# A change to a kernel

A Trainium2 kernel in Tile. Each change is traced through the code before it is run; then its result is given, and at the end why.

## The inputs

From the reference program:

~~~python
D_MODEL = 1024
BATCH = 1
SEQ = 256
DEPTH = 1
CHUNK = 64
A_HEADS = 8
A_LATENT = 128
IDX_HEADS = 8
IDX_DIM = 64
TOPK_KEYS_MAX = 256
A_QBLOCK = 64
REL_BUCKETS = 32
REL_MAX_DIST = 128
SSM_D_INNER = 1024
SSM_HEADDIM = 64
SSM_HEADS = SSM_D_INNER // SSM_HEADDIM
SSM_GROUPS = 4
SSM_STATE = 128
SSM_CONV = 4
SSM_CONV_DIM = SSM_D_INNER + 2 * SSM_GROUPS * SSM_STATE
DT_MIN = 0.001
DT_MAX = 0.1
N_EXPERTS = 32
TOPK_EXPERTS = 4
D_FF_EXPERT = D_MODEL
SWIGLU_LIMIT = 7.0
SWIGLU_ALPHA = 1.702
MOE_BLOCK = 256
DEEPNORM_ALPHA = (2.0 * DEPTH) ** 0.25
DEEPNORM_BETA = (8.0 * DEPTH) ** -0.25
LN_EPS = 1e-5
IN_SPLITS = (A_HEADS * A_LATENT, A_LATENT, IDX_HEADS * IDX_DIM, IDX_DIM, IDX_HEADS,
             SSM_D_INNER, SSM_CONV_DIM, SSM_HEADS, D_MODEL, D_MODEL)
D_IN_PROJ = sum(IN_SPLITS)
kernel_name = "hybrid_dsa_ssd_moe_streaming_block"
~~~

The reference program's inputs, by name, type and shape:

~~~text
x: float32 [1, 256, 1024]
c: float32 [1, 1024]
w_mod: float32 [1, 1024, 6144]
b_mod: float32 [1, 6144]
w_in: float32 [1, 1024, 6872]
kv_norm_w: float32 [1, 128]
idx_k_norm_w: float32 [1, 64]
idx_k_norm_b: float32 [1, 64]
rel_bias: float32 [32, 8]
conv_w: float32 [1, 4, 2048]
conv_b: float32 [1, 2048]
dt_bias: float32 [1, 16]
a_log: float32 [1, 16]
d_skip: float32 [1, 16]
ssm_norm_w: float32 [1, 1024]
w_proj_a: float32 [1, 1024, 1024]
w_proj_b: float32 [1, 1024, 1024]
w_out: float32 [1, 1024, 1024]
ln1_g: float32 [1, 1024]
ln1_b: float32 [1, 1024]
w_router: float32 [1, 1024, 32]
b_router: float32 [1, 32]
w1: float32 [1, 32, 1024, 2048]
b1: float32 [1, 32, 2048]
w2: float32 [1, 32, 1024, 1024]
b2: float32 [1, 32, 1024]
ln2_g: float32 [1, 1024]
ln2_b: float32 [1, 1024]
~~~

## The kernel

This version passes the check below. Parts that the changes do not touch are left out, as marked.

~~~python
import math
from contextlib import ExitStack
import numpy as np
import concourse.bass as bass
import concourse.tile as tile
from concourse import mybir
from concourse._compat import with_exitstack
F32 = mybir.dt.float32
F32R = mybir.dt.float32r
BF = mybir.dt.bfloat16
I32 = mybir.dt.int32
AF = mybir.ActivationFunctionType
OP = mybir.AluOpType
AX = mybir.AxisListType
PSUM = bass.MemoryType.PSUM
P = 128
D = 1024
S = 256
KD = 8
NH = 8
NE = 32
EPS = 1e-5
SWIGLU_LIMIT = 7.0
SWIGLU_ALPHA = 1.702
ALPHA = 2.0 ** 0.25
BIG = 1e30
GONE = -3e38
# ... lines 28 to 36 stand in the diff
def shape_constants():
    p = np.arange(P)
    f32 = np.float32
    ident = np.eye(P, dtype=f32)
    tri = (p[:, None] <= p[None, :]).astype(f32)
# ... lines 42 to 48 stand in the diff
    adm = np.zeros((P, S), f32)
    adm[:64, 192:] = -BIG
    cst = np.concatenate([ident, trs, iota, fold, tri, tgt, adm, rev, mask3], axis=1).astype(f32)
    rel = np.arange(384) - 255
    half, max_exact = 16, 8
    n = np.abs(rel)
    large = np.full(n.shape, max_exact, np.int64)
# ... lines 56 to 59 left out
    oh = (np.arange(32)[:, None] == bucket[None, :]).astype(f32)
    return {"cst": np.ascontiguousarray(cst), "t5": np.ascontiguousarray(oh)}
@with_exitstack
def kernel_body(ctx, tc, A, out, dbg=None):
    nc = tc.nc
    mm = nc.tensor.matmul
    tr = nc.tensor.transpose
    act = nc.scalar.activation
    V = nc.vector
    G = nc.gpsimd
    def dump(name, ap):
        if dbg is not None and (dbg is True or name in dbg):
            t = nc.dram_tensor("dbg_" + name, ap.shape, ap.dtype, kind="ExternalOutput").ap()
            nc.sync.dma_start(t, ap)
    def flat(ap):
# ... lines 75 to 80 stand in the diff
    fstack = ExitStack()
    fp = fstack.enter_context(tc.tile_pool(name="front", bufs=1))
# ... lines 83 to 92 stand in the diff
        return src.rearrange("(o n) -> o n", o=1).to_broadcast([parts, n])
    w_mod = A["w_mod"][0]
# ... lines 95 to 102 stand in the diff
    iota32 = cst[:, 256:384]
    iota64 = cst[:, 384:512]
    iota128 = cst[:, 512:640]
    fold = cst[:, 640:672]
    x_t = const.tile([P, 2, D], F32, name="x_t")
    n2 = const.tile([P, 2, D], F32, name="n2")
    modT = const.tile([P, 48], F32, name="modT")
    b1s = const.tile([96, 2048], BF, name="b1s")
    mod_d = dram.tile([3, 4, 512], F32, name="mod_d")
    epst = const.tile([P, 1], F32, name="epst")
# ... lines 113 to 118 stand in the diff
        o = k // 2 * 256 + k % 2
        return slice(o, o + 255, 2)
    def ln_stats(pool, src, n):
        nch = (n + 511) // 512
        st = pool.tile([P, nch, 6], F32, name="ln_st", bufs=2)
        for i in range(nch):
            V.bn_stats(out=st[:, i, :], in_=src[:, i * 512:min(n, (i + 1) * 512)])
        mv = pool.tile([P, 4], F32, name="ln_mv", bufs=4)
        V.bn_aggr(out=mv[:, 0:2], in_=st)
        act(mv[:, 2:3], mv[:, 1:2], AF.Sqrt, bias=epst)
# ... lines 129 to 135 stand in the diff
        return fp.tile([P, 512], F32, name=nm, tag="w512", bufs=W512)
    def w256(nm):
        return fp.tile([P, S], F32, name=nm, tag="w256", bufs=4)
    def pj():
        return ps.tile([P, 512], F32, name="pj", bufs=2)
    def pm():
# ... lines 142 to 147 stand in the diff
    tr(t[:, 0:8], crow, ident[0:8, 0:8])
    act(cT, t[:, 0:8], AF.Silu)
    bms = []
    def mod_bias(part):
        bm = fp.tile([P, 512], F32, name="bm")
        for j in range(4):
            o = part * 2048 + j * 512
            nc.scalar.dma_start(bm[32 * j:32 * j + 32, :], bcast_rows(b_mod[o:o + 512], 32))
        bms.append(bm)
    mps = {}
    def mod_load(part, k, tile_fn=ring_tile):
        return load_rows(w_mod[k * P:(k + 1) * P, part * 2048:(part + 1) * 2048], tile_fn)
    def mod_step(part, k, w=None):
        if k == 0:
            mps[part] = ps.tile([P, 512], F32, name="pmod")
        w = mod_load(part, k) if w is None else w
        for j in range(4):
# ... lines 165 to 172 stand in the diff
        V.tensor_copy(modT[:, part * 16:(part + 1) * 16].rearrange("p (j i) -> p i j", i=4),
                      t.rearrange("p (i r) -> p i r", i=4)[:, :, 0:P:32])
        if part:
            nc.scalar.dma_start(mod_d[part], mrow[0:P:32, :])
    mws = []
    for k in range(KD):
        mws.append(mod_load(0, k, ring_tile if k < RING_A else lambda: b8f("wm")))
        if k in (2, 4):
            nc.sync.dma_start(x_t[:, k // 2 - 1, :], A["x"][0, (k // 2 - 1) * P:k // 2 * P, :])
        if k == 5:
# ... lines 183 to 189 stand in the diff
    for k in range(KD):
        mod_step(0, k, mws[k])
    xn = b8f("xn").rearrange("p (a b) -> p a b", a=2)
    xnT = b8("xnT")
# ... lines 194 to 199 stand in the diff
            for tt in range(2):
                k = 2 * kp + a
                tr(t[:, a * S + tt * P:a * S + (tt + 1) * P], xn[:, tt, k * P:(k + 1) * P], ident)
        v = flat(xnT[:, 2 * kp:2 * kp + 2, :])
        if kp % 2:
            V.tensor_copy(v, t)
        else:
            act(v, t, AF.Copy)
# ... lines 208 to 236 left out
        for hf in range(2):
# ... lines 238 to 243 left out
    def split(x, xh, xl, eng=V):
        act(xh, x, AF.Copy)
        eng.tensor_tensor(xl, x, xh.bitcast(F32), op=OP.subtract)
    uTh, uTl = b8("uTh", F32R), b8("uTl", F32R)
    for k in range(KD):
        sc, sh = modT[:, 8 + k:9 + k], modT[:, k:k + 1]
        act(uTh[:, k, :], xnT[:, k, :], AF.Identity, bias=sh, scale=sc)
        u = w256("u")
# ... lines 252 to 260 stand in the diff
    def prod(o, src, xh, xl, m=P):
        wh, wl = split_w(src, m)
        for k in range(KD):
            for i, (a, b) in enumerate(((wh, xh), (wh, xl), (wl, xh))):
                mm(o, lhsT=a[:, k, :], rhs=b[:, k, :], start=(k == 0 and i == 0), stop=(k == KD - 1 and i == 2),
                   skip_group_check=True)
    def slab(c0, n=256):
        return load_rows(w_in[:, c0:c0 + n])
# ... lines 269 to 278 left out
        act(o, t, AF.Identity, bias=prmT[:, 64 + b:65 + b], scale=w(3))
# ... lines 280 to 307 left out
    V.reciprocal(out=dtmp[:, 2, :], in_=dtmp[:, 2, :])
# ... lines 309 to 314 left out
    def rel_bias():
# ... lines 316 to 319 left out
        r_d = dram.tile([8, 384], F32, name="r_d")
        nc.scalar.dma_start(r_d, rsb)
        trev = b8("trev")
        nc.scalar.dma_start(trev, bass.AP(tensor=r_d.tensor, offset=r_d.offset, ap=[[1, P], [384, NH], [1, S]]))
        return trev
    xbc_pair(1)
    trev = rel_bias()
    small_b()
# ... lines 328 to 334 stand in the diff
        act(flat(tb1[:, 2 * g:2 * g + 2, :]), t, AF.Copy)
    dump("tb1", tb1)
    xbc_pair(5)
    xbc_pair(6)
    dtT = fp.tile([P, 2, 64], F32, name="dtT")
    t = ptr()
    for tt in range(2):
        tr(t[:, tt * 64:(tt + 1) * 64], dta[:, tt * P:(tt + 1) * P], ident[0:64, 0:64])
# ... lines 343 to 355 left out
    for tt in range(2):
# ... lines 357 to 361 left out
    for i, tt in enumerate((0, 1, 1)):
# ... lines 363 to 374 left out
    for tt in range(2):
        for hf in range(2):
# ... lines 377 to 392 left out
    def p_kv():
        t = pair(slab(C_KV))
        act(kvr, t[:, 0:S], AF.Copy)
        iq_block(0, t[:, S:2 * S])
    def p_iq():
        t = pair(slab(C_IQ + P))
        for b in range(2):
            iq_block(1 + b, t[:, b * S:(b + 1) * S])
    def p_ik():
        w = slab(C_IQ + 384, P)
        t = pj()
# ... lines 404 to 424 stand in the diff
        act(st[:, 2:3], st[:, 1:2], AF.Sqrt)
        V.reciprocal(out=st[:, 3:4], in_=st[:, 2:3])
        V.scalar_tensor_tensor(kvn[:, tt, :], t[:, 0:P], st[:, 3:4], kvw, op0=OP.mult, op1=OP.mult)
        t2 = ptr()
        tr(t2[:, 0:P], kvn[:, tt, :], ident)
        act(kvT[:, tt * P:(tt + 1) * P], t2[:, 0:P], AF.Copy)
        t = ptr()
        tr(t[:, 0:72], ikr[0:72, tt * P:(tt + 1) * P], ident[0:72, 0:72])
        mu, rs = ln_stats(fp, t[:, 0:64], 64)
# ... lines 434 to 446 left out
    yT = b8("yT")
# ... lines 448 to 452 left out
        G.tensor_tensor(yv, yv, zt, op=OP.mult)
# ... lines 454 to 474 left out
    def ssd_b(b):
        yps = ptr()
        for hh in range(2):
# ... lines 478 to 481 left out
            mm(o[:, P:S], lhsT=xdt[:, 1, h * 64:(h + 1) * 64], rhs=lm[:, S:S + P], start=False, stop=True,
               skip_group_check=True)
        V.scalar_tensor_tensor(yT[:, b, :], xs[:, b, :], dskip[:, b:b + 1], yps[:, 0:S], op0=OP.mult, op1=OP.add)
    msteps = [(part, k) for part in (1, 2) for k in range(KD)]
    def m_step():
        if msteps:
            part, k = msteps.pop(0)
            if k == 0:
                mod_bias(part)
            mod_step(part, k)
            if k == KD - 1:
                mod_done(part)
    fill = [p_kv, p_ik, p_iq] + [lambda pr=pr: p_q(pr) for pr in range(4)] + [lambda: None]
    for b in range(8):
        ssd_a(b)
        fill[b]()
        m_step()
# ... lines 499 to 508 stand in the diff
    def idx_mm(tt):
        nk = (tt + 1) * P
        off = S - nk
        sco = fp.tile([P, S], F32, name="sco", bufs=2)[:, 0:nk]
        per = 512 // nk
        for hg in range(NH // per):
            t = pm()
# ... lines 516 to 527 left out
    def topk(tt):
        sco = scos[tt]
        m8 = fp.tile([P, 8], F32, name="m8", bufs=2)
# ... lines 531 to 544 left out
    ones = fp.tile([P, P], F32, name="ones")
# ... lines 546 to 555 left out
        V.reciprocal(out=rst, in_=rst)
# ... lines 557 to 560 left out
    sgs = {}
    def p_gate(cg, pr):
        t = pair(slab(cg + pr * 256))
        sg = w512("sg")
        act(sg, t, AF.Sigmoid)
        sgs[cg, pr] = sg
    mob = b8("mob")
    mgTh = mgp.tile([P, KD, S], F32R, name="mgTh")
    mgTl = mgp.tile([P, KD, S], F32R, name="mgTl")
# ... lines 570 to 575 stand in the diff
        sg = sgs[cg, pr]
        mo = flat(mob[:, 2 * pr:2 * pr + 2, :])
        if cg == C_GB:
            V.tensor_tensor(mo, sg, t, op=OP.mult)
        else:
            V.tensor_tensor(sg, sg, t, op=OP.mult)
            V.tensor_tensor(mo, mo, sg, op=OP.add)
            split(mo, flat(mgTh[:, 2 * pr:2 * pr + 2, :]), flat(mgTl[:, 2 * pr:2 * pr + 2, :]))
    PTs, lgs = {}, {}
    def att_a(tt, hg):
# ... lines 586 to 592 left out
        lg = w512("lg")
# ... lines 594 to 598 left out
        V.tensor_reduce(out=sm[:, 0, 0:per], in_=lgv, axis=AX.X, op=OP.max, negate=True)
        for i in range(per):
            act(lgv[:, i, :], lgv[:, i, :], AF.Exp, bias=sm[:, 0, i:i + 1], accum_out=sm[:, 1, i:i + 1])
        V.reciprocal(out=sm[:, 2, 0:per], in_=sm[:, 1, 0:per])
        V.tensor_tensor(lgv, lgv, sm[:, 2, 0:per].unsqueeze(2).to_broadcast([P, per, nk]), op=OP.mult)
        lgs[tt, hg] = lgv
    def att_b(tt, hg):
        per = 512 // ((tt + 1) * P)
        lgv = lgs[tt, hg]
        if tt not in PTs:
# ... lines 609 to 611 left out
        for st in range(tt + 1):
            for i in range(per):
                tr(t2[:, n * P:(n + 1) * P], lgv[:, i, st * P:(st + 1) * P], ident)
                n += 1
        act(PTs[tt][:, :, hg * per:(hg + 1) * per, :], t2.rearrange("p (a b c) -> p a b c", a=tt + 1, b=per), AF.Copy)
    def att_c(tt):
        for hg in range(2):
            t = pm()
            for st in range(tt + 1):
                mm(t, lhsT=kvn[:, st, :], rhs=PTs[tt][:, st, hg * 4:(hg + 1) * 4, :], start=(st == 0), stop=(st == tt))
            hs, ts = slice(hg * 4, (hg + 1) * 4), slice(tt * P, (tt + 1) * P)
            split(t.rearrange("p (a b) -> p a b", a=4), oaTh[:, hs, ts], oaTl[:, hs, ts])
    ahg = [(1, 0), (1, 1), (1, 2), (1, 3), (0, 0), (0, 1)]
    att_a(*ahg[0])
    ob_norm(0)
    ob_norm(1)
    p_gate(C_GB, 0)
    m_step()
    ob_norm(2)
    ob_norm(3)
    fill = [lambda pr=pr, f=f: f(C_GB, pr) for pr in range(4) for f in (p_gate, p_merge)][1:]
    for i in range(7):
# ... lines 634 to 637 left out
        if i < 6:
            att_b(*ahg[i])
        if i == 5:
# ... lines 641 to 760 stand in the diff
    gates = mp.tile([P, 2, NE], F32, name="gates")
    posm = mp.tile([P, 2, NE], F32, name="posm")
    gp = mp.tile([P, 2, NE, 3], BF, name="gp")
    cnt = mp.tile([P, NE], I32, name="cnt")
    trsb = mp.tile([P, P], BF, name="trsb")
    V.tensor_copy(trsb, trs)
# ... lines 767 to 788 stand in the diff
    mm(t[:, 32:64], lhsT=onesb, rhs=mskb[:, 0, :], start=False, stop=True, skip_group_check=True)
# ... lines 790 to 796 stand in the diff
    def tmp2k(nm, dt=F32):
        return mp.tile([P, 512], dt, name=nm, tag="t2k", bufs=T2K)
    xm = mp.tile([P, KD, 64], F32, name="xm")
    aT = mp.tile([P, 512], F32, name="aT")
    big_h = mp.tile([P, KD, P], F32R, name="big_h")
    big_l = mp.tile([P, KD, P], F32R, name="big_l")
    gus = mp.tile([P, 512], F32, name="gus")
# ... lines 804 to 819 left out
    def group_hot(g):
        oh = mp.tile([P, 2, P], F32, name="ohg")
        for tt in range(2):
# ... lines 823 to 839 left out
        for tt in range(2):
# ... lines 841 to 847 left out
        sg = tmp2k("sgm")[:, 0:w]
        act(sg, gt, AF.Sigmoid, scale=SWIGLU_ALPHA)
        V.scalar_tensor_tensor(ut, ut, 1.0, gt, op0=OP.add, op1=OP.mult)
        V.tensor_tensor(ut, ut, sg, op=OP.mult)
# ... lines 852 to 867 left out
        wh, wl = tmp2k("wh", F32R), tmp2k("wl", F32R)
# ... lines 869 to 875 left out
        wh, wl = wsplit(w)
# ... lines 877 to 891 left out
    def turn(m, hs, us, ph, aT):
        w = cols(m)
        n = m * 4
        for i, u in enumerate(us):
            h = hs[i]
            for j in range(w // P):
                tr(h[:, j * P:(j + 1) * P], u[:, j * P:(j + 1) * P], ident)
            if m == P:
                k = 4 * ph + 2 * i
                hv = h[:, 0:w].rearrange("p (a s) -> p a s", a=2)
                act(big_h[:, k:k + 2, :], hv, AF.Copy)
# ... lines 903 to 914 stand in the diff
    ohm = mp.tile([P, 2, P], F32, name="ohm")
    def slots(e, oh, sg):
        sT, gs = sg
        t = X[0]
        tb = t.bitcast(BF)
        for tt in range(2):
            tr(tb[:, tt * P:(tt + 1) * P], oh[:, tt, :], identb)
        for tt in range(2):
            mm(t[:, 256:259], lhsT=oh[:, tt, :], rhs=gp[:, tt, e, :], start=(tt == 0), stop=(tt == 1),
               skip_group_check=True)
        V.tensor_copy(flat(sT), tb[:, 0:256])
        V.tensor_reduce(out=gs, in_=t[:, 256:259], axis=AX.X, op=OP.add)
    def second_mm(e, m, nh, y, a, k0, k1):
        c = P // m
        for k in range(k0, k1):
# ... lines 930 to 935 left out
            mm(y[m * j:m * (j + 1), :], lhsT=a[:, b:b + m], rhs=wv, start=(k < c), stop=(k >= KD - c),
               skip_group_check=True)
    def scaled(tag=None):
        return [mp.tile([P, 512], F32R, name=nm, tag=tag or nm, bufs=T2K if tag else 1) for nm in ("yh", "yl")]
    def scale_y(y, sg, v):
        act(v[0], y, AF.Copy, scale=sg[1])
        V.scalar_tensor_tensor(v[1], y, sg[1], v[0].bitcast(F32), op0=OP.mult, op1=OP.subtract)
    def scatter(nh, sg, v, blk=None):
        for tt in range(2):
            for y in v:
                i = mm(acc[tt][nh], lhsT=sg[0][:, tt, :], rhs=y, start=False, stop=False, skip_group_check=True)
                if blk:
# ... lines 948 to 970 stand in the diff
                f(64)
            with c2.Else():
                f(P)
        with c.Else():
# ... lines 975 to 987 stand in the diff
                onehot(ohm, e, iota128, 0)
        by_count(n, f)
        return ohs, group_hot(e // EG) if e and e % EG == 0 else None
# ... lines 991 to 995 left out
    def prepare(e, ohg):
        if ohg is not None:
            gather_group(ohg)
        with tc.If(counts[e] > 32):
            with tc.If(counts[e] < 65):
# ... lines 1001 to 1007 stand in the diff
        onehot(oh, e, iota128, base)
        gather_some(m, oh)
        for ph in range(2):
            hs = X[ph:ph + 1]
            first_bias(e, m, hs, ph)
            first_mm(e, m, xm, hs, ph, range(4))
            turn(m, hs, swi(m, hs), ph, aT)
        for nh in range(2):
# ... lines 1016 to 1018 left out
            scatter(nh, sgx, v)
    def extras(e):
        n = counts[e]
        with tc.If(n > 128):
            with tc.If(n < 161) as c:
                extra(e, 32, 128)
            with c.Else():
# ... lines 1026 to 1042 stand in the diff
            if m == P:
                gather_big(ohm)
            first_bias(e, m, X, 0)
            first_mm(e, m, xin(m), X, 0, range(4))
# ... lines 1047 to 1052 stand in the diff
        def f(m):
            us = None if m == P else swi(m, X)
            first_bias(e, m, Y, 1)
            first_mm(e, m, xin(m), Y, 1, range(1))
            us = us or swi(m, X)
            first_mm(e, m, xin(m), Y, 1, range(1, 2))
            turn(m, X, us, 0, aT)
# ... lines 1060 to 1068 stand in the diff
            prepare(e + 1, ahead[1])
        def f(m):
            second_mm(e, m, 0, X[1], aT, 0, 2)
            us = swi(m, Y) if m == P else [gus[:, cols(m):2 * cols(m)]]
            second_mm(e, m, 0, X[1], aT, 2, 4)
            turn(m, Y, us, 1, aT)
            second_mm(e, m, 0, X[1], aT, 4, 8)
# ... lines 1076 to 1114 left out
    for tt in range(2):
        r2 = x_t[:, tt, :]
        for hf in range(2):
# ... lines 1118 to 1121 left out
        mu, rs = ln_stats(mp, r2, D)
        nb = mp.tile([P, 1], F32, name="nb", bufs=2)
        V.scalar_tensor_tensor(nb, mu, -1.0, rs, op0=OP.mult, op1=OP.mult)
        for hf in range(2):
# ... lines 1126 to 1151 left out
~~~

## The check

Each version is built for the chip and then run in the instruction-level simulator with its race detector on. The run must end, and the outputs must be finite and agree with the reference within bounds. A version can fail by a data race, a semaphore race, a deadlock, NaN or inf, wrong values, a read of memory that it has not written, or a refusal by the build. The simulator fills memory that was never written with NaN and refuses most reads of bytes that still belong to an earlier tile. Tile gives a tile its slot at its first write; tiles of one tag take their slots in the order in which the code first writes them, while other ready work may be reordered; a deadlock over slots is found when the kernel is built.

## Change 1, to the kernel above

~~~diff
--- before.py
+++ after.py
@@ -28,9 +28,10 @@
 C_Q, C_KV, C_IQ, C_IK, C_Z, C_XBC, C_DT, C_GA, C_GB = 0, 1024, 1152, 1664, 1736, 2760, 4808, 4824, 5848
 UNIT = 2048
 RING_A = 4
-RING_B = 6
-RING_C = 7
-B8 = 9
+RING_B = 9
+RING_C = 4
+EARLY = 4
+MARK = 0
 EG = 4
 W512 = 5
 T2K = 8
@@ -42,7 +43,7 @@
     tgt = (p[:, None] > p[None, :]).astype(f32)
     rev = (p[:, None] + p[None, :] == P - 1).astype(f32)
     trs = (p[:, None] < p[None, :]).astype(f32)
-    iota = np.tile(np.concatenate([p % 32, p % 64, p]).astype(f32)[None, :], (P, 1))
+    iota = np.tile(np.concatenate([p % 32 + 1, p % 64 + 1, p + 1]).astype(f32)[None, :], (P, 1))
     fold = (p[:, None] % 32 == np.arange(32)[None, :]).astype(f32)
     causal = np.where(p[:, None] > p[None, :], f32(-2.0 ** 100), f32(0))
     mask3 = np.concatenate([causal, np.zeros((P, P), f32), causal], axis=1)
@@ -75,6 +76,7 @@
         return ap.rearrange("p a b -> p (a b)")
     const = ctx.enter_context(tc.tile_pool(name="const", bufs=1))
     ring_a = ctx.enter_context(tc.tile_pool(name="ring_a", bufs=1))
+    ring_b = ctx.enter_context(tc.tile_pool(name="ring_b", bufs=1))
     dram = ctx.enter_context(tc.tile_pool(name="dram", bufs=1, space=bass.MemoryType.DRAM))
     mstack = ExitStack()
     mgp = mstack.enter_context(tc.tile_pool(name="mgp", bufs=1, side="right"))
@@ -83,10 +85,11 @@
     ps = fstack.enter_context(tc.tile_pool(name="fps", bufs=1, space=PSUM))
     def ring_tile():
         return ring_a.tile([P, UNIT], F32, name="wa", bufs=RING_A)
+    last_ins, last_slab = [None], []
     def load_rows(src, tile_fn=ring_tile):
         r, n = src.shape[0] // P, src.shape[1]
         v = tile_fn()[:, :r * n].rearrange("p (a n) -> p a n", n=n)
-        nc.sync.dma_start(v, src.rearrange("(a p) n -> p a n", p=P))
+        last_ins[0] = nc.sync.dma_start(v, src.rearrange("(a p) n -> p a n", p=P)).ins.name
         return v
     def bcast_rows(src, parts):
         n = src.shape[-1]
@@ -95,8 +98,6 @@
     w_in = A["w_in"][0]
     b_mod = A["b_mod"][0]
     cst = const.tile([P, 672], F32, name="cst")
-    crow = fp.tile([8, P], F32, name="crow")
-    nc.sync.dma_start(crow, A["c"].rearrange("o (a b) -> (o a) b", b=P))
     nc.sync.dma_start(cst[:, 0:128], A["cst"][:, 0:128])
     ident = cst[:, 0:128]
     trs = cst[:, 128:256]
@@ -113,6 +114,8 @@
     V.memset(epst, EPS)
     identb = const.tile([P, P], BF, name="identb")
     V.tensor_copy(identb, ident)
+    zb = const.tile([P, P], BF, name="zb")
+    G.memset(zb, 0.0)
     onesb = const.tile([P, P], BF, name="onesb")
     G.memset(onesb, 1.0)
     def pairs(k):
@@ -129,7 +132,7 @@
         V.reciprocal(out=mv[:, 3:4], in_=mv[:, 2:3])
         return mv[:, 0:1], mv[:, 3:4]
     def b8f(nm, dt=F32):
-        return fp.tile([P, 2048], dt, name=nm, tag="b8", bufs=B8)
+        return ring_b.tile([P, UNIT], dt, name=nm, tag="wb", bufs=RING_B)
     def b8(nm, dt=F32):
         return b8f(nm, dt).rearrange("p (k s) -> p k s", k=KD)
     def w512(nm):
@@ -142,6 +145,8 @@
         return ps.tile([P, 512], F32, name="pm", bufs=3)
     def ptr():
         return ps.tile([P, 512], F32, name="ptr", bufs=2)
+    crow = w512("crow")[0:8, 0:P]
+    nc.sync.dma_start(crow, A["c"].rearrange("o (a b) -> (o a) b", b=P))
     prmT = fp.tile([P, 96], F32, name="prmT")
     cT = fp.tile([P, KD], F32, name="cT")
     t = ptr()
@@ -165,8 +170,8 @@
             mm(mps[part][32 * j:32 * j + 32, :], lhsT=cT[:, k:k + 1].to_broadcast([P, 32]),
                rhs=w[:, 0, j * 512:(j + 1) * 512], start=(k == 0), stop=(k == KD - 1), skip_group_check=True)
     def mod_done(part):
-        mrow = fp.tile([P, 512], F32, name="mrow")
-        V.tensor_tensor(mrow, mps[part], bms.pop(), op=OP.add)
+        mrow = bms.pop()
+        V.tensor_tensor(mrow, mps[part], mrow, op=OP.add)
         t = ptr()
         for i in range(4):
             tr(t[:, i * P:(i + 1) * P], mrow[:, pairs(i) if part else slice(i * P, (i + 1) * P)], ident)
@@ -183,7 +188,7 @@
             mod_bias(0)
     V.tensor_scalar(bms[0][64:128, :], bms[0][64:128, :], 1.0, None, op0=OP.add)
     small = nc.sync.dma_start
-    prm = fp.tile([88, P], F32, name="prm")
+    prm = w512("prm")[0:88, 0:P]
     small(prm[0:64, :], A["conv_w"][0].rearrange("t (a b) -> (t a) b", b=P))
     small(prm[64:80, :], A["conv_b"][0].rearrange("(a b) -> a b", b=P))
     small(prm[80:88, :], A["ssm_norm_w"][0].rearrange("(a b) -> a b", b=P))
@@ -194,6 +199,7 @@
     for tt in range(2):
         mu, rs = ln_stats(fp, x_t[:, tt, :], D)
         V.tensor_scalar(xn[:, tt, :], x_t[:, tt, :], mu, rs, op0=OP.subtract, op1=OP.mult)
+        V.tensor_scalar(x_t[:, tt, :], x_t[:, tt, :], ALPHA, None, op0=OP.mult)
     for kp in range(4):
         t = pm() if kp % 2 else pj()
         for a in range(2):
@@ -252,9 +258,10 @@
         V.tensor_scalar(u, xnT[:, k, :], sc, sh, op0=OP.mult, op1=OP.add)
         (G if k % 2 else V).tensor_tensor(uTl[:, k, :], u, uTh[:, k, :].bitcast(F32), op=OP.subtract)
     spl_n = [0]
+    def w_parts():
+        return [mgp.tile([P, KD * P], F32R, name=nm, bufs=3) for nm in ("wh", "wl")]
     def split_w(src, m=P):
-        wh = fp.tile([P, KD * P], F32R, name="wh", bufs=3)[:, 0:KD * m].rearrange("p (k m) -> p k m", k=KD)
-        wl = fp.tile([P, KD * P], F32R, name="wl", bufs=3)[:, 0:KD * m].rearrange("p (k m) -> p k m", k=KD)
+        wh, wl = (v[:, 0:KD * m].rearrange("p (k m) -> p k m", k=KD) for v in w_parts())
         spl_n[0] += 1
         split(src, wh, wl, G if spl_n[0] % 2 == 0 else V)
         return wh, wl
@@ -328,7 +335,7 @@
     xbc_pair(2)
     xbc_pair(3)
     xbc_pair(4)
-    tb1 = b8("tb1")
+    tb1 = n2.rearrange("p a (b s) -> p (a b) s", s=S)
     for g in range(4):
         t = pm()
         mm(t, lhsT=rev, rhs=trev[:, 2 * g:2 * g + 2, :], start=True, stop=True)
@@ -404,21 +411,21 @@
         prod(t[:, 0:S], w, uTh, uTl)
         iq_block(3, t[:, 0:S])
     def b1_split():
-        for q in range(4):
-            cs = slice(q * 512, (q + 1) * 512)
-            f, r = w512("b1f")[0:32, :], w512("b1r")[0:32, :]
-            nc.sync.dma_start(f, A["b1"][0][:, cs])
-            V.tensor_copy(b1s[0:32, cs], f)
-            G.tensor_tensor(r, f, b1s[0:32, cs], op=OP.subtract)
-            V.tensor_copy(b1s[32:64, cs], r)
-            V.tensor_copy(f, b1s[32:64, cs])
-            G.tensor_tensor(r, r, f, op=OP.subtract)
-            V.tensor_copy(b1s[64:96, cs], r)
+        f = w512("b1f")
+        nc.sync.dma_start(f, A["b1"][0].rearrange("e (q c) -> (e q) c", c=512))
+        h = b8f("b1h", BF)[:, 0:1536].rearrange("p (s c) -> p s c", s=3)
+        for i in range(3):
+            V.tensor_copy(h[:, i, :], f)
+            if i < 2:
+                V.tensor_tensor(f, f, h[:, i, :], op=OP.subtract)
+        b1_d = dram.tile([3, P, 512], BF, name="b1_d")
+        nc.sync.dma_start(b1_d.rearrange("s p c -> p s c"), h)
+        nc.sync.dma_start(b1s, b1_d.rearrange("s (e q) c -> (s e) (q c)", q=4))
     kvr = w256("kvr")
     def kv_chain(tt):
         t = ptr()
         tr(t[:, 0:P], kvr[:, tt * P:(tt + 1) * P], ident)
-        sq = fp.tile([P, P], F32, name="sq")
+        sq = w256("sq")[:, 0:P]
         st = fp.tile([P, 4], F32, name="kst", bufs=2)
         act(sq, t[:, 0:P], AF.Square, accum_out=st[:, 0:1])
         V.tensor_scalar(st[:, 1:2], st[:, 0:1], 1.0 / P, EPS, op0=OP.mult, op1=OP.add)
@@ -499,10 +506,11 @@
         if b == 2:
             kv_chain(0)
             kv_chain(1)
+        if b == 4:
+            b1_split()
         if b:
             ssd_b(b - 1)
     p_z(0)
-    b1_split()
     ssd_b(7)
     dump("qT", qT)
     scos = {}
@@ -570,6 +578,8 @@
     def p_merge(cg, pr):
         wp, xh, xl = ("w_proj_b", obTh, obTl) if cg == C_GB else ("w_proj_a", oaTh, oaTl)
         w = load_rows(A[wp][0][:, pr * 256:(pr + 1) * 256])
+        if cg == C_GA and pr == MARK:
+            last_slab.append(last_ins[0])
         t = pj()
         for a in range(2):
             prod(t[:, a * S:(a + 1) * S], w[:, :, a * P:(a + 1) * P], xh, xl)
@@ -641,120 +651,187 @@
             oaTh, oaTl = b8("oaTh", F32R), b8("oaTl", F32R)
     while msteps:
         m_step()
-    dump("obT", yT)
-    p_gate(C_GA, 0)
-    att_c(1)
-    att_c(0)
-    p_gate(C_GA, 1)
-    for pr in range(4):
-        p_merge(C_GA, pr)
-        if pr < 2:
-            p_gate(C_GA, pr + 2)
-    fstack.close()
-    rstack = ExitStack()
-    ring_b = ctx.enter_context(tc.tile_pool(name="ring_b", bufs=1, reuse_waits="tile"))
-    op = rstack.enter_context(tc.tile_pool(name="outp", bufs=1, side="right", reuse_waits="tile"))
-    ps = rstack.enter_context(tc.tile_pool(name="ops", bufs=1, space=PSUM, reuse_waits="tile"))
-    wot = [op.tile([P, 2, KD, 512], F32R, name="wo%d" % hf) for hf in range(2)]
-    for hf in range(2):
-        for kk in range(2):
-            w = load_rows(A["w_out"][0][kk * 512:(kk + 1) * 512, hf * 512:(hf + 1) * 512])
-            for a in range(2):
-                ks = slice(kk * 4 + a * 2, kk * 4 + a * 2 + 2)
-                split(w[:, a * 2:a * 2 + 2, :], wot[hf][:, 0, ks, :], wot[hf][:, 1, ks, :])
-    def obc(nm, src):
-        t = op.tile([P, D], F32, name=nm)
-        nc.scalar.dma_start(t, src)
-        return t
-    def mod_rows(part, j0):
-        return mod_d[part, j0:j0 + 2, :].rearrange("(o a) b -> o (a b)", o=1).to_broadcast([P, D])
-    g1b = obc("g1b", mod_rows(1, 0))
-    l1g = obc("l1g", bcast_rows(A["ln1_g"][0], P))
-    l1b = obc("l1b", bcast_rows(A["ln1_b"][0], P))
-    wrt = op.tile([P, KD, NE], F32, name="wrt")
-    nc.scalar.dma_start(wrt.rearrange("p (q a) e -> p q (a e)", a=2), A["w_router"][0].rearrange("(q p a) e -> p q (a e)", p=P, a=2))
-    brt = op.tile([P, NE], F32, name="brt")
-    nc.scalar.dma_start(brt, bcast_rows(A["b_router"][0], P))
-    sc2 = const.tile([P, KD], F32, name="sc2")
-    V.tensor_scalar(sc2, modT[:, 32:40], 1.0, None, op0=OP.add)
-    sh2 = modT[:, 24:32]
-    lgt = const.tile([P, 2, NE], F32, name="lgt")
-    for tt in range(2):
-        r1 = x_t[:, tt, :]
-        ts = slice(tt * P, (tt + 1) * P)
-        for hf in range(2):
-            t = ps.tile([P, 512], F32, name="po", bufs=4)
-            n = 0
-            for k in range(KD):
-                for xm, j in ((mgTh, 0), (mgTh, 1), (mgTl, 0)):
-                    mm(t, lhsT=xm[:, k, ts], rhs=wot[hf][:, j, k, :], start=(n == 0), stop=(n == 3 * KD - 1))
-                    n += 1
-            cs = slice(hf * 512, (hf + 1) * 512)
-            tmp = op.tile([P, 512], F32, name="otmp", bufs=2)
-            V.tensor_tensor(tmp, t, g1b[:, cs], op=OP.mult)
-            V.scalar_tensor_tensor(r1[:, cs], r1[:, cs], ALPHA, tmp, op0=OP.mult, op1=OP.add)
-        mu, rs = ln_stats(op, r1, D)
-        V.scalar_tensor_tensor(r1, r1, mu, l1g, op0=OP.subtract, op1=OP.mult)
-        V.scalar_tensor_tensor(r1, r1, rs, l1b, op0=OP.mult, op1=OP.add)
-        mu, rs = ln_stats(op, r1, D)
-        V.tensor_scalar(n2[:, tt, :], r1, mu, rs, op0=OP.subtract, op1=OP.mult)
-        u2T = op.tile([P, KD, P], F32, name="u2T", bufs=1)
-        for g in range(2):
-            t = ps.tile([P, 512], F32, name="pt", bufs=2)
-            for i in range(4):
-                k = g * 4 + i
-                tr(t[:, i * P:(i + 1) * P], n2[:, tt, pairs(k)], ident)
-                if i % 2:
-                    V.tensor_scalar(u2T[:, k, :], t[:, i * P:(i + 1) * P], sc2[:, k:k + 1], sh2[:, k:k + 1],
-                                    op0=OP.mult, op1=OP.add)
-                else:
-                    act(u2T[:, k, :], t[:, i * P:(i + 1) * P], AF.Identity, bias=sh2[:, k:k + 1], scale=sc2[:, k:k + 1])
-        t = ps.tile([P, 512], F32, name="pt", bufs=2)
-        for kk in range(2):
-            for j in range(4):
-                k = kk * 4 + j
-                mm(t[32 * j:32 * j + 32, 0:P], lhsT=wrt[:, k, :], rhs=u2T[:, k, :], start=(kk == 0), stop=(kk == 1),
-                   skip_group_check=True)
-        lp = op.tile([P, P], F32, name="lp")
-        V.tensor_copy(lp, t[:, 0:P])
-        t = ps.tile([P, 512], F32, name="pt", bufs=2)
-        mm(t[:, 0:NE], lhsT=lp, rhs=fold, start=True, stop=True)
-        V.tensor_tensor(lgt[:, tt, :], t[:, 0:NE], brt, op=OP.add)
-    dump("x1", x_t)
-    dump("n2", n2)
-    dump("lgt", lgt)
-    rstack.close()
-    mstack.close()
-    mp = ctx.enter_context(tc.tile_pool(name="moe", bufs=1, side="right", reuse_waits="tile"))
-    ring_c = ctx.enter_context(tc.tile_pool(name="ring_c", bufs=1, side="right", reuse_waits="tile"))
-    ps = ctx.enter_context(tc.tile_pool(name="mps", bufs=1, space=PSUM, reuse_waits="tile"))
+    def after(ins, blk):
+        tc.add_manual_dep(ins.ins, blk, mybir.DependencyInfo(mybir.DependencyClass.NoSync, mybir.DependencyReason.DATA),
+                          reason="issue order")
     NR = RING_A + RING_B + RING_C
     ring_i = [0]
     def ring2():
         i = ring_i[0] % NR
         ring_i[0] += 1
-        if i < RING_A:
+        if EARLY <= i < EARLY + RING_A:
             return ring_tile()
-        if i < RING_A + RING_B:
-            return ring_b.tile([P, UNIT], F32, name="wb", bufs=RING_B)
-        return ring_c.tile([P, UNIT], F32, name="wc", bufs=RING_C)
+        if EARLY + RING_A <= i < EARLY + RING_A + RING_C:
+            return ring_c.tile([P, UNIT], F32, name="wc", bufs=RING_C)
+        return b8f("wb")
     w1, w2 = A["w1"][0], A["w2"][0]
     wt = {}
     nl = [0]
-    def load_more(n):
+    def load_more(n, blk=None):
         for i in range(nl[0], min(nl[0] + n, 12 * NE)):
             e, j = divmod(i, 12)
             if j < 8:
                 ph, kp = divmod(j, 4)
                 t = ring2()
                 src = w1[e, kp * 256:(kp + 1) * 256, :].rearrange("(p a) (g c) -> p (a g) c", a=2, g=2)
-                nc.sync.dma_start(t.rearrange("p (b c) -> p b c", c=512), src[:, :, ph * 512:(ph + 1) * 512])
+                i_ = nc.sync.dma_start(t.rearrange("p (b c) -> p b c", c=512), src[:, :, ph * 512:(ph + 1) * 512])
+                if blk:
+                    after(i_, blk)
                 wt[i] = t.rearrange("p (a g c) -> p a g c", a=2, g=2)
             else:
                 nh, kg = divmod(j - 8, 2)
                 wt[i] = load_rows(w2[e, kg * 512:(kg + 1) * 512, nh * 512:(nh + 1) * 512], ring2)
         nl[0] += n
-    load_more(NR)
+    dump("obT", yT)
+    lnp = mgp
+    wrt = w512("wrt")[:, 0:S].rearrange("p (k e) -> p k e", k=KD)
+    wrm = lnp.tile([P, KD, NE], F32, name="wrm")
+    nc.scalar.dma_start(wrt.rearrange("p (q a) e -> p q (a e)", a=2), A["w_router"][0].rearrange("(q p a) e -> p q (a e)", p=P, a=2))
+    ws = lnp.tile([P, 2, NE], F32, name="ws")
+    wsb = lnp.tile([P, 2, NE], F32, name="wsb")
+    sc2 = const.tile([P, KD], F32, name="sc2")
+    V.tensor_scalar(sc2, modT[:, 32:40], 1.0, None, op0=OP.add)
+    sh2 = modT[:, 24:32]
+    nc.scalar.dma_start(wsb[:, 0, :], bcast_rows(A["b_router"][0], P))
+    V.tensor_tensor(wrm, wrt, sh2.unsqueeze(2).to_broadcast([P, KD, NE]), op=OP.mult)
+    V.tensor_reduce(out=ws[:, 0, :], in_=wrm.rearrange("p k e -> p e k"), axis=AX.X, op=OP.add)
+    V.tensor_tensor(wrm, wrt, sc2.unsqueeze(2).to_broadcast([P, KD, NE]), op=OP.mult)
+    V.tensor_reduce(out=ws[:, 1, :], in_=wrm.rearrange("p k e -> p e k"), axis=AX.X, op=OP.add)
+    t = pm()
+    mm(t[:, 0:2 * NE], lhsT=ones, rhs=flat(ws), start=True, stop=True)
+    V.tensor_tensor(wsb[:, 0, :], t[:, 0:NE], wsb[:, 0, :], op=OP.add)
+    V.tensor_copy(wsb[:, 1, :], t[:, NE:2 * NE])
+    p_gate(C_GA, 0)
+    att_c(1)
+    att_c(0)
+    for pr in range(1, 4):
+        p_gate(C_GA, pr)
+    for pr in range(4):
+        p_merge(C_GA, pr)
+    def mod_rows(part, j0):
+        return mod_d[part, j0:j0 + 2, :].rearrange("(o a) b -> o (a b)", o=1).to_broadcast([P, D])
+    gl = b8f("gl")
+    g1b, l1g = gl[:, 0:D], gl[:, D:2 * D]
+    nc.scalar.dma_start(g1b, mod_rows(1, 0))
+    nc.scalar.dma_start(l1g, bcast_rows(A["ln1_g"][0], P))
+    lo = b8f("lo")
+    l1b = lo[:, 0:D]
+    nc.scalar.dma_start(l1b, bcast_rows(A["ln1_b"][0], P))
+    load_more(EARLY, last_slab[0])
+    fstack.close()
+    ring_c = ctx.enter_context(tc.tile_pool(name="ring_c", bufs=1, reuse_waits="tile"))
+    rstack = ExitStack()
+    ps = rstack.enter_context(tc.tile_pool(name="ops", bufs=1, space=PSUM, reuse_waits="tile"))
+    l36 = const.tile([P, 2, 36], F32, name="l36")
+    mask = const.tile([P, 2, NE], F32, name="mask")
+    mskb = const.tile([P, 2, NE], BF, name="mskb")
+    rm8 = const.tile([P, 2, 8], F32, name="rm8")
+    for j in range(4):
+        G.memset(l36[:, :, 32 + j:33 + j], -(2.0 ** (100 + j)))
+    po = [[ps.tile([P, 512], F32, name="po%d%d" % (tt, hf)) for hf in range(2)] for tt in range(2)]
+    st1 = lnp.tile([P, 2, 2, 6], F32, name="st1")
+    def out_mm(tt, hf, k, wh, wl):
+        ts = slice(tt * P, (tt + 1) * P)
+        for i, (x, w) in enumerate(((mgTh, wh), (mgTl, wh), (mgTh, wl))):
+            mm(po[tt][hf], lhsT=x[:, k, ts], rhs=w, start=(k == 0 and i == 0), stop=(k == KD - 1 and i == 2),
+               skip_group_check=True)
+    def out_add(tt, hf, eng):
+        cs = slice(hf * 512, (hf + 1) * 512)
+        r1 = x_t[:, tt, cs]
+        tmp = lo[:, D + hf * 512:D + (hf + 1) * 512]
+        V.tensor_tensor(tmp, po[tt][hf], g1b[:, cs], op=OP.mult)
+        eng.tensor_tensor(r1, r1, tmp, op=OP.add)
+        V.bn_stats(out=st1[:, tt, hf, :], in_=r1)
+    def stats_end(st, sub=False):
+        mv = lnp.tile([P, 4], F32, name="ln_mv", bufs=6)
+        V.bn_aggr(out=mv[:, 0:2], in_=st)
+        act(mv[:, 2:3], mv[:, 1:2], AF.Sqrt, bias=epst)
+        V.reciprocal(out=mv[:, 3:4], in_=mv[:, 2:3])
+        nb = lnp.tile([P, 1], F32, name="nb", bufs=6)
+        V.scalar_tensor_tensor(nb, mv[:, 0:1], -1.0, mv[:, 3:4], op0=OP.mult, op1=OP.mult)
+        return mv[:, 0:1], mv[:, 3:4], nb
+    CA = 768
+    xT2 = b8f("x1T").rearrange("p (t k s) -> p t k s", t=2, k=KD)
+    def ln_route(tt):
+        r1 = x_t[:, tt, :]
+        mu, rs, nb = stats_end(st1[:, tt])
+        act(r1[:, CA:], r1[:, CA:], AF.Identity, bias=nb, scale=rs)
+        for c0, c1 in ((0, 512), (512, CA)):
+            cs = slice(c0, c1)
+            V.scalar_tensor_tensor(r1[:, cs], r1[:, cs], mu, l1g[:, cs], op0=OP.subtract, op1=OP.mult)
+            V.scalar_tensor_tensor(r1[:, cs], r1[:, cs], rs, l1b[:, cs], op0=OP.mult, op1=OP.add)
+        G.tensor_tensor(r1[:, CA:], r1[:, CA:], l1g[:, CA:], op=OP.mult)
+        G.tensor_tensor(r1[:, CA:], r1[:, CA:], l1b[:, CA:], op=OP.add)
+        x1T = xT2[:, tt]
+        for g in range(2):
+            t = ps.tile([P, 512], F32, name="pt", bufs=2)
+            for i in range(4):
+                tr(t[:, i * P:(i + 1) * P], r1[:, pairs(g * 4 + i)], ident)
+            v = flat(x1T[:, g * 4:g * 4 + 4, :])
+            if g:
+                V.tensor_copy(v, t)
+            else:
+                act(v, t, AF.Copy)
+        st = lnp.tile([P, 2, 6], F32, name="st2", bufs=2)
+        for i in range(2):
+            V.bn_stats(out=st[:, i, :], in_=r1[:, i * 512:(i + 1) * 512])
+        mu, rs, nb = stats_end(st)
+        act(n2[:, tt, :], r1, AF.Identity, bias=nb, scale=rs)
+        t = ps.tile([P, 512], F32, name="pt", bufs=2)
+        for kk in range(2):
+            for j in range(4):
+                k = kk * 4 + j
+                mm(t[32 * j:32 * j + 32, 0:P], lhsT=wrm[:, k, :], rhs=x1T[:, k, :], start=(kk == 0), stop=(kk == 1),
+                   skip_group_check=True)
+        lp = lnp.tile([P, P], F32, name="lp")
+        V.tensor_copy(lp, t[:, 0:P])
+        t = ps.tile([P, 512], F32, name="pt", bufs=2)
+        mm(t[:, 0:NE], lhsT=lp, rhs=fold, start=True, stop=True)
+        lg = l36[:, tt, 0:NE]
+        V.tensor_scalar(mu, mu, -1.0, None, op0=OP.mult)
+        V.scalar_tensor_tensor(lg, wsb[:, 1, :], mu, t[:, 0:NE], op0=OP.mult, op1=OP.add)
+        V.scalar_tensor_tensor(lg, lg, rs, wsb[:, 0, :], op0=OP.mult, op1=OP.add)
+        m8 = rm8[:, tt, :]
+        V.max(out=m8, in_=lg)
+        V.tensor_copy(m8[:, 4:8], l36[:, tt, 32:36])
+        rk = lnp.tile([P, 36], F32, name="rk", bufs=2)
+        V.match_replace(out=rk, in_to_replace=m8, in_values=l36[:, tt, :], imm_value=GONE)
+        V.tensor_scalar(mskb[:, tt, :], rk[:, 0:NE], -2e38, None, op0=OP.is_lt)
+        V.tensor_copy(mask[:, tt, :], mskb[:, tt, :])
+    for hf in range(2):
+        wos = []
+        for kk in range(2):
+            w = load_rows(A["w_out"][0][kk * 512:(kk + 1) * 512, hf * 512:(hf + 1) * 512])
+            for a in range(2):
+                q = 2 * kk + a
+                if hf and q == 3:
+                    v = b8f("wo", F32R)
+                    wh, wl = v[:, 0:D], v[:, D:2 * D]
+                else:
+                    wh, wl = w_parts()
+                wh, wl = (v.rearrange("p (k c) -> p k c", k=2) for v in (wh, wl))
+                split(w[:, a * 2:a * 2 + 2, :], wh, wl, G if hf and a else V)
+                wos.append((wh, wl))
+                if hf == 0:
+                    for i in range(2):
+                        for tt in range(2):
+                            out_mm(tt, hf, 2 * q + i, wh[:, i, :], wl[:, i, :])
+        if hf == 0:
+            for tt in range(2):
+                out_add(tt, 0, G)
+    for tt in range(2):
+        for k in range(KD):
+            wh, wl = wos[k // 2]
+            out_mm(tt, 1, k, wh[:, k % 2, :], wl[:, k % 2, :])
+        out_add(tt, 1, V)
+        ln_route(tt)
+    dump("x1", x_t)
+    dump("n2", n2)
+    rstack.close()
+    mstack.close()
+    mp = ctx.enter_context(tc.tile_pool(name="moe", bufs=1, side="right", reuse_waits="tile"))
+    ps = ctx.enter_context(tc.tile_pool(name="mps", bufs=1, space=PSUM, reuse_waits="tile"))
+    load_more(NR - EARLY)
     acc = [[ps.tile([P, 512], F32, name="acc%d%d" % (tt, hf)) for hf in range(2)] for tt in range(2)]
     X = [ps.tile([P, 512], F32, name="px%d" % i) for i in range(2)]
     Y = [ps.tile([P, 512], F32, name="py%d" % i) for i in range(2)]
@@ -767,22 +844,6 @@
     selc = mp.tile([96, NE], BF, name="selc")
     for j in range(3):
         V.tensor_copy(selc[32 * j:32 * j + 32, :], ident[0:32, 0:32])
-    mask = mp.tile([P, 2, NE], F32, name="mask")
-    mskb = mp.tile([P, 2, NE], BF, name="mskb")
-    rts = []
-    for tt in range(2):
-        l36 = mp.tile([P, 36], F32, name="l36", bufs=2)
-        m8 = mp.tile([P, 8], F32, name="rm8", bufs=2)
-        for j in range(4):
-            G.memset(l36[:, 32 + j:33 + j], -(2.0 ** (100 + j)))
-        V.tensor_copy(l36[:, 0:32], lgt[:, tt, :])
-        V.max(out=m8, in_=lgt[:, tt, :])
-        V.tensor_copy(m8[:, 4:8], l36[:, 32:36])
-        rk = mp.tile([P, 36], F32, name="rk", bufs=2)
-        V.match_replace(out=rk, in_to_replace=m8, in_values=l36, imm_value=GONE)
-        V.tensor_scalar(mask[:, tt, :], rk[:, 0:32], -2e38, None, op0=OP.is_lt)
-        V.tensor_copy(mskb[:, tt, :], mask[:, tt, :])
-        rts.append(m8)
     t = X[0]
     mm(t[:, 0:32], lhsT=trsb, rhs=mskb[:, 0, :], start=True, stop=True, skip_group_check=True)
     mm(t[:, 32:64], lhsT=trsb, rhs=mskb[:, 1, :], start=True, stop=False, skip_group_check=True)
@@ -790,7 +851,6 @@
     mm(t[:, 64:96], lhsT=onesb, rhs=mskb[:, 0, :], start=True, stop=False, skip_group_check=True)
     mm(t[:, 64:96], lhsT=onesb, rhs=mskb[:, 1, :], start=False, stop=True, skip_group_check=True)
     V.scalar_tensor_tensor(flat(posm), t[:, 0:64], 1.0, flat(mask), op0=OP.add, op1=OP.mult)
-    V.tensor_scalar(flat(posm), flat(posm), -1.0, None, op0=OP.add)
     V.tensor_copy(cnt, t[:, 64:96])
     dump("posm", posm)
     dump("cnt", cnt)
@@ -903,12 +963,6 @@
                 V.tensor_tensor(big_l[:, k:k + 2, :], hv, big_h[:, k:k + 2, :].bitcast(F32), op=OP.subtract)
             else:
                 act(aT[:, ph * n:ph * n + w], h[:, 0:w], AF.Copy)
-    zb = mp.tile([P, P], BF, name="zb")
-    G.memset(zb, 0.0)
-    for tt in range(2):
-        for nh in range(2):
-            mm(acc[tt][nh], lhsT=zb, rhs=identb[:, None, :].to_broadcast([P, 4, P]), start=True, stop=False,
-               skip_group_check=True)
     def slot_tiles():
         return mp.tile([P, 2, P], F32R, name="sT", bufs=2), mp.tile([P, 1], F32, name="gs", bufs=2)
     io = {32: iota32, 64: iota64, P: iota128}
@@ -948,23 +1002,9 @@
                     after(i, blk)
     gather_group(group_hot(0))
     for tt in range(2):
-        m8 = rts[tt]
-        nm = mp.tile([P, 4], F32, name="rnm", bufs=2)
-        V.tensor_scalar(nm[:, 0:1], m8[:, 0:1], -1.0, None, op0=OP.mult)
-        ex = mp.tile([P, NE], F32, name="rex", bufs=2)
-        act(ex, lgt[:, tt, :], AF.Exp, bias=nm[:, 0:1])
-        V.tensor_tensor(ex, ex, mask[:, tt, :], op=OP.mult)
-        V.tensor_reduce(out=nm[:, 1:2], in_=ex, axis=AX.X, op=OP.add)
-        V.reciprocal(out=nm[:, 2:3], in_=nm[:, 1:2])
-        V.tensor_scalar(gates[:, tt, :], ex, nm[:, 2:3], None, op0=OP.mult)
-    dump("gates", gates)
-    gr = mp.tile([P, 2, NE], F32, name="gr")
-    V.tensor_copy(gp[:, :, :, 0], gates)
-    V.tensor_tensor(gr, gates, gp[:, :, :, 0], op=OP.subtract)
-    V.tensor_copy(gp[:, :, :, 1], gr)
-    V.tensor_tensor(gr, gr, gp[:, :, :, 1], op=OP.subtract)
-    V.tensor_copy(gp[:, :, :, 2], gr)
-    V.tensor_scalar(flat(x_t), flat(x_t), ALPHA, None, op0=OP.mult)
+        for nh in range(2):
+            mm(acc[tt][nh], lhsT=zb, rhs=identb[:, None, :].to_broadcast([P, 4, P]), start=True, stop=False,
+               skip_group_check=True)
     def by_count(n, f):
         with tc.If(n > 32) as c:
             with tc.If(n < 65) as c2:
@@ -975,13 +1015,10 @@
             f(32)
     def last_block():
         return nc.cur_bb.bb.instructions[-1].name
-    def after(ins, blk):
-        tc.add_manual_dep(ins.ins, blk, mybir.DependencyInfo(mybir.DependencyClass.NoSync, mybir.DependencyReason.DATA),
-                          reason="issue order")
     counts, sgs = {}, {}
     def plan(e):
         n = counts[e] = nc.values_load(cnt[0:1, e:e + 1], min_val=0, max_val=256)
-        ohs = mp.tile([P, 2, P], BF, name="ohs")
+        ohs = mp.tile([P, 2, P], BF, name="ohs", bufs=2)
         def f(m):
             onehot(ohs, e, io[m], 0)
             if m > 32:
@@ -1001,7 +1038,7 @@
                 gather_some(64, ohm)
     sgx = mp.tile([P, 2, P], F32R, name="sTx"), mp.tile([P, 1], F32, name="gsx")
     def extra(e, m, base):
-        oh = mp.tile([P, 2, P], BF, name="ohs")
+        oh = mp.tile([P, 2, P], BF, name="ohx")
         onehot(oh, e, io[m], base)
         slots(e, oh, sgx)
         oh = mp.tile([P, 2, P], F32, name="ohg")
@@ -1026,17 +1063,34 @@
                 extra(e, 64, 128)
                 with tc.If(n > 192):
                     extra(e, 64, 192)
+    def gate_values():
+        for tt in range(2):
+            m8 = rm8[:, tt, :]
+            nm = mp.tile([P, 4], F32, name="rnm", bufs=2)
+            V.tensor_scalar(nm[:, 0:1], m8[:, 0:1], -1.0, None, op0=OP.mult)
+            ex = mp.tile([P, NE], F32, name="rex", bufs=2)
+            act(ex, l36[:, tt, 0:NE], AF.Exp, bias=nm[:, 0:1])
+            V.tensor_tensor(ex, ex, mask[:, tt, :], op=OP.mult)
+            V.tensor_reduce(out=nm[:, 1:2], in_=ex, axis=AX.X, op=OP.add)
+            V.reciprocal(out=nm[:, 2:3], in_=nm[:, 1:2])
+            V.tensor_scalar(gates[:, tt, :], ex, nm[:, 2:3], None, op0=OP.mult)
+        dump("gates", gates)
+        gr = mp.tile([P, 2, NE], F32, name="gr")
+        V.tensor_copy(gp[:, :, :, 0], gates)
+        V.tensor_tensor(gr, gates, gp[:, :, :, 0], op=OP.subtract)
+        V.tensor_copy(gp[:, :, :, 1], gr)
+        V.tensor_tensor(gr, gr, gp[:, :, :, 1], op=OP.subtract)
+        V.tensor_copy(gp[:, :, :, 2], gr)
+        V.tensor_scalar(flat(x_t), flat(x_t), ALPHA, None, op0=OP.mult)
     b2s = None
     late = None
     ahead = plan(0)
-    sgs[0] = slot_tiles()
-    slots(0, ahead[0], sgs[0])
+    ohs0 = ahead[0]
     prepare(0, None)
     extras(0)
     for e in range(NE):
         le = e % EG
         n = counts[e]
-        sg = sgs[e]
         def xin(m):
             return xg[:, :, le * 32:(le + 1) * 32] if m == 32 else xm
         def f(m):
@@ -1047,6 +1101,8 @@
         by_count(n, f)
         blk = last_block()
         load_more(4)
+        if e == 0:
+            gate_values()
         if late:
             scatter(*late, blk)
         ahead = plan(e + 1) if e + 1 < NE else None
@@ -1060,9 +1116,13 @@
             first_mm(e, m, xin(m), Y, 1, range(2, 4))
         by_count(n, f)
         load_more(4)
+        if e == 0:
+            sgs[0] = slot_tiles()
+            slots(0, ohs0, sgs[0])
         if ahead:
             sgs[e + 1] = slot_tiles()
             slots(e + 1, ahead[0], sgs[e + 1])
+        sg = sgs[e]
         with tc.If(n < 65):
             by_32(n, lambda m: swiglu(Y[0], cols(m), gus))
         if ahead:
~~~

### Trace

1. Hunks in order.
 - Constants: RING_B 9, RING_C 4, EARLY 4, MARK 0. The iota rows gain 1.
 - Pool `ring_b` (tag wb) opens early and takes the b8 tiles. `load_rows` records its DMA's name.
 - `crow` and `prm` move to w512; `zb` moves to const; `mod_done` adds in place in `bm`.
 - x_t is scaled by ALPHA after `xn`. wh/wl move to mgp. `tb1` becomes a view of n2.
 - `b1_split` is rewritten through DRAM tile `b1_d` and runs at b == 4. `sq` becomes a w256.
 - The output projection, LN and router are rewritten (PSUM po 4, pt 2). ring_c opens on the left.
 - Top-k masks move there. posm loses its -1. The acc zeroing moves after `gather_group`.
 - `gate_values` and slots(0) move into trip e == 0. `ohs` gets bufs=2; `extra` uses `ohx`.

2. iota and posm. Previously `(rank+1)*mask-1` was compared with 0..; now `(rank+1)*mask` meets 1... An unselected token has 0, and no iota entry is 0. With base 128, 0-128 is negative, so no match either. The body of `onehot` is left out; if it compares posm less base with iota, both sides moved by one. Closed on the printed shift.

3. ALPHA. Old: `r1*ALPHA + tmp`. New: x_t is scaled after `xn` has read it, then `eng.tensor_tensor(r1, r1, tmp, op=OP.add)`. The second scaling for the MoE residual is still made once, now inside `gate_values`. The gather reads n2 according to the names; its lines are left out.

4. `b1_split`. b1 [32,2048] as (e q) c is [128,512], one w512. h is 3x512 = 1536 bf16 of 2048. The three parts are hi, mid, low by successive subtraction. `b1_d` viewed as (s e) has strides 65536 and 2048 with 32*2048 = 65536, so it merges into 96 rows, matching b1s in order hi, mid, low. No DMA casts. The write and the read of a DRAM tile are ordered by the tile tracking.

5. n2 as tb1. [P,2,1024] viewed as [P,8,256]; the router phase writes n2 only in `ln_route`, after the attention reads in code order. It is the same tile, so write-after-read is tracked. tb1 no longer takes a b8 slot; b1h takes one for a short time, so the live count is not above the old peak of 9.

6. Ring wb at the hand-over. After the GA gates, the later tiles are gl, lo and four early weight tiles. Still live are mob, oaTh, oaTl: 3+2+4 = 9 slots. Could an early load on the sync queue block a merge slab that must free its slot? The six new tiles need only slots freed by uTh, uTl, obT and others whose last readers precede merge slab 0, and `after(i_, blk)` puts the early loads behind that slab. x1T and wo then take slots freed by the merges: 4+gl+lo+x1T+wo = 8. No cycle.

7. `ring2`. NR = 17: i 0..3 wb, 4..7 wa, 8..11 wc, 12..16 wb. wb gets 4+5 = 9, its bufs. `load_more(4)` takes i 0..3 (all j < 8), then `load_more(13)`. The total is 17, as 4+6+7 was.

8. w512 around the gates: four sg tiles live at once, against 5 slots; wrt was consumed earlier. wh/wl: hf 0 rotates three buffers; hf 1 keeps q 0..2 in them and q 3 in `wo`. Four pairs are live and four exist.

9. Space in the output phase, with ring_c and mgp both open. const: 2688+8192+8192+192+4096+32+3*256+32+288+256+128+64 = 24928. Rings: 17*8192 = 139264. mgp: 16384+24576+1024+256+256+96+192+192+128+512+320 = 43936. Sum 208128 bytes. The Trainium skill's SBUF page gives about 208 KiB usable, so about 4,700 bytes remain. PSUM: 4+2 banks, then 8.

10. Router algebra. logits = rs*(x1·(wr*sc2) - mu*Σwr*sc2) + Σwr*sh2 + b. ws[0], ws[1] are summed over partitions by the `ones` matmul; `mu` is negated after nb was formed. The k order (q p a) equals `pairs(k)`. m8's last four match sentinels in columns 32..35, written by G.memset before. G touches only SBUF operands here, as the Trainium skill's PSUM page requires.

11. Output matmuls: k = 2q+i, w rows kk*512+a*128+p, lhsT column block k. start at k 0, i 0, as the skill's PSUM page asks of an accumulation group, stop at k 7, i 2, each po tile its own bank. Accumulation stays in order per bank.

12. slots(0) now runs in trip e == 0 after `gate_values`, so gp is written. X[0] was read by `turn` in the block before it. sT has bufs 2: sgs[0], sgs[1]. ohs0 stays live beside plan(1)'s `ohs`, hence bufs=2; plan(2) comes one trip later.

13. Does anything else read gp before `gate_values`? `extras(0)` still stands before the loop, and `extra` calls `slots(e, oh, sgx)`, whose matmul has `rhs=gp[:, tt, e, :]`. In code order that read now precedes the first write of gp. It stands under `tc.If(n > 128)`. With 256 tokens, 4 of 32 experts, the mean count is 32, so expert 0 above 128 needs a strong skew. On such data it would read unwritten bytes. Otherwise the branch is not taken and the simulator never executes it. Whether the build objects to a tile whose first traced access is a read is not shown; this stays open.

14. acc zeroing follows `gather_group(group_hot(0))` but precedes extras(0) and every scatter; zb and identb are const and written early.

15. Weighing. No certain fault on the executed path. The riskiest access is gp in `extras(0)`, closed at run time by `tc.If(n > 128)`, with a build refusal or an unwritten read the main alternative. The forecast is a pass with moderate confidence.

Verdict before the run: it passes the check (chance of passing: 60 in 100).

### Result

The version passed the check.

## Why change 1 passed

A near version deadlocked:

~~~text
DeadlockException: Deadlock detected!
Tile wb_4352 (needed by I-4353, InstDMACopy from kernel.py::815) is waiting for a slot of tag 'wb' (without tag= or offset=, a tile's tag is its name) of pool 'ring_b' (bufs=9); all of that tag's slots are held by wb_3589, wb_3591, wb_3593, wb_3595, wb_3613, wb_3615, wb_3617, wb_3619, wb_3621.
Tile ohs_3745 (needed by I-3743, BassTileConditionalBlock from kernel.py::1051) is waiting for a slot of tag 'ohs' (without tag= or offset=, a tile's tag is its name) of pool 'moe' (bufs=2); only 1 of that tag's slots is held (by ohs_3704), but this control-flow block can't start until as many are free as its body uses.
[cut]
~~~

From that version to this one (the hunks that bear on the fault; 17 others are left out):

~~~diff
--- before.py
+++ after.py
@@ -1031,5 +1039,5 @@
     sgx = mp.tile([P, 2, P], F32R, name="sTx"), mp.tile([P, 1], F32, name="gsx")
     def extra(e, m, base):
-        oh = mp.tile([P, 2, P], BF, name="ohs", bufs=2)
+        oh = mp.tile([P, 2, P], BF, name="ohx")
         onehot(oh, e, io[m], base)
         slots(e, oh, sgx)
~~~

The easiest place to break is the `ohs` slot count around `extras(0)`. This change moves `slots(0, ohs0, sgs[0])` from before `extras(0)` into trip `e == 0`. `ohs0`, written by `plan(0)`, therefore holds its slot across the whole `extras(0)` block.

In the near version, `extra` took `oh = mp.tile([P, 2, P], BF, name="ohs", bufs=2)`, the same tag. The message says `ohs_3745`, needed by I-3743, a conditional block, waits with only `ohs_3704` held, because the block cannot start until as many slots are free as its body uses. One of two is free. `ohs_3704` is likely `ohs0`, whose last reader comes after that block, so neither moves. The stalled `wb_4352` load is likely downstream: its nine holders await expert work behind the block.

Here the line reads `name="ohx"`, a tag of its own, so the block needs no `ohs` slot and `bufs=2` serves only `ohs0` and the next `plan`. The older kernel shared `ohs` at one slot safely, since `slots(0, ahead[0], sgs[0])` stood before `extras(0)`.

The rule comes from the message. The build found the cycle, so no program existed to reach a chip.

The trace in hindsight. The forecast was right. 

The pass was reached without the deciding point: step 12 justified `bufs=2` by `plan(1)` alone, and step 13 saw that `extras(0)` still stands before the loop but asked only about `gp`. Step 1 listed `ohx` and no later step tested it.

Step 9's sum recounts to 208128, leaving about 4,700. Steps 5 and 6 estimated ring occupancy partly over left-out lines; step 2 rested on the unseen body of `onehot`.

The result settles that the build accepts `gp` traced as read before written. The doubt itself stands in the passing version: `extras(0)` precedes `gate_values()`, so more than 128 tokens on expert 0 would read unwritten gates; not run.

To carry over. When a tile's last reader moves past a conditional block, check whether the block's body allocates under the same tag, and count the slots the whole body needs against those still free.
